# A change to a kernel

A Trainium2 kernel in Tile for eight cores. Each change is traced through the code before it is run; then its result is given, and at the end why.

## The inputs

From the reference program:

~~~python
D_MODEL = 1024
BATCH = 1
SEQ = 128
DEPTH = 2
DEC_BATCH = 1
DEC_SEQ = 1024
PAST_LEN = 256
GRID_W = 64
N_MIXERS = 2
N_HYENA = (DEPTH + 1) // 2
N_MLA = DEPTH // 2
EPS = 1e-6
HY_WIDTH = D_MODEL
SHORT_CONV = 3
FILTER_BANDS = 16
FILTER_EMB = 1 + 2 * FILTER_BANDS
FILTER_HIDDEN = 64
FAST_DECAY_PCT = 0.3
SLOW_DECAY_PCT = 1.5
DECAY_TARGET = 1e-2
N_HEADS = 16
Q_LORA = 384
KV_LORA = 256
QK_NOPE = 64
QK_ROPE = 32
V_HEAD = 64
ROPE_THETA = 10000.0
Q_BLOCK = 128
MLA_IN = Q_LORA + KV_LORA + QK_ROPE + N_HEADS * V_HEAD
kernel_name = 'hybrid_hyena_mla_diffusion_step'
_drawn_inputs = setup_float32
def setup_float32(seed: int = 0) -> dict:
    key = jax.random.key(0)
    ks = iter(jax.random.split(key, 40))
    f32 = jnp.float32
    def nrm(shape, s=1.0):
        return jax.random.normal(next(ks), shape, f32) * s
    D = D_MODEL
    return {
        'x_prompt': nrm((BATCH, SEQ, D)),
        'x_sample': nrm((DEC_BATCH, DEC_SEQ, D)),
        'cache_ckv': nrm((DEC_BATCH, N_MLA, PAST_LEN, KV_LORA)),
        'cache_kpe': nrm((DEC_BATCH, N_MLA, PAST_LEN, QK_ROPE)),
        'c': nrm((DEC_BATCH, D)),
        'c_ctx': nrm((D,)),
        'norm_w': 1.0 + nrm((DEPTH, D), 0.02),
        'ada_w': nrm((DEPTH, D, 3 * D), 0.5 * D ** -0.5),
        'ada_b': nrm((DEPTH, 3 * D), 0.02),
        'hy_w_in': nrm((N_HYENA, D, 4 * HY_WIDTH), D ** -0.5),
        'hy_conv_w': nrm((N_HYENA, SHORT_CONV, 3 * HY_WIDTH), 0.5),
        'hy_conv_b': nrm((N_HYENA, 3 * HY_WIDTH), 0.02),
        'hy_f_w1': nrm((N_HYENA, FILTER_EMB, FILTER_HIDDEN), FILTER_EMB ** -0.5),
        'hy_f_b1': nrm((N_HYENA, FILTER_HIDDEN), 0.02),
        'hy_f_freq': 1.0 + nrm((N_HYENA, FILTER_HIDDEN), 0.1),
        'hy_f_w2': nrm((N_HYENA, FILTER_HIDDEN, FILTER_HIDDEN), FILTER_HIDDEN ** -0.5),
        'hy_f_b2': nrm((N_HYENA, FILTER_HIDDEN), 0.02),
        'hy_f_w3': nrm((N_HYENA, FILTER_HIDDEN, 2 * HY_WIDTH), FILTER_HIDDEN ** -0.5),
        'hy_f_bias': nrm((N_HYENA, HY_WIDTH), 0.1),
        'hy_w_out': nrm((N_HYENA, HY_WIDTH, D), HY_WIDTH ** -0.5),
        'mla_w_in': nrm((N_MLA, D, MLA_IN), D ** -0.5),
        'mla_q_norm': 1.0 + nrm((N_MLA, Q_LORA), 0.02),
        'mla_w_qb': nrm((N_MLA, Q_LORA, N_HEADS * (QK_NOPE + QK_ROPE)), Q_LORA ** -0.5),
        'mla_kv_norm': 1.0 + nrm((N_MLA, KV_LORA), 0.02),
        'mla_w_kvb': nrm((N_MLA, KV_LORA, N_HEADS * (QK_NOPE + V_HEAD)), KV_LORA ** -0.5),
        'mla_w_o': nrm((N_MLA, N_HEADS * V_HEAD, D), (N_HEADS * V_HEAD) ** -0.5),
        'final_norm': 1.0 + nrm((D,), 0.02),
    }
def setup_float32(seed=0):
    import zlib
    import numpy as np
    out = dict(_drawn_inputs(seed))
    spreads = {}
    factors = {'cache_ckv': 8.0,
     'cache_kpe': 8.0,
     'norm_w': 2.977,
     'hy_conv_b': 8.0,
     'hy_f_b1': 8.0,
     'hy_f_freq': 8.0,
     'hy_f_b2': 8.0,
     'hy_f_bias': 3.347,
     'mla_q_norm': 8.0,
     'mla_kv_norm': 7.321,
     'final_norm': 7.588}
    for name, (base, spread) in spreads.items():
        noise = np.random.default_rng([zlib.crc32(name.encode()), seed]).standard_normal(out[name].shape)
        drawn = base * np.exp(spread * noise) if base else spread * noise
        out[name] = __import__('jax').numpy.asarray(drawn.astype(out[name].dtype))
    for name, factor in factors.items():
        out[name] = (out[name] * factor).astype(out[name].dtype)
    return out
def setup_inputs():
    return {k: jnp.asarray(v).astype(jnp.bfloat16) for k, v in setup_float32(0).items()}
~~~

## The kernel

This version passes the check below. Parts that the changes do not touch are left out, as marked.

~~~python
import math
import ml_dtypes
import numpy as np
import concourse.bass as bass
from concourse import mybir
from concourse.kernels.custom_comms.operand import get_peer_info
from concourse.libnrt import PhysicalAddress, logical_to_physical_core_id
from concourse.kernels.custom_comms.mesh import tile_mesh_allgather_device, tile_mesh_alltoall_device
AF = mybir.ActivationFunctionType
ALU = mybir.AluOpType
AX = mybir.AxisListType
BF = mybir.dt.bfloat16
H = mybir.dt.float16
F32 = mybir.dt.float32
G8 = [list(range(8))]
# ... lines 16 to 26 left out
def _consts():
# ... lines 28 to 46 left out
    P = np.stack(
        [
            np.cos(angp(k)) / 16.0,
            np.sin(angp(ks)) / 16.0,
            (np.cos(angp(k)) * wp).T,
            (np.sin(angp(ks)) * wp).T,
# ... lines 53 to 62 left out
    P = np.concatenate([P, ex[None]])
# ... lines 64 to 78 left out
    mx = math.log(1e-2) / 0.3
    mn = math.log(1e-2) / 1.5
    d = np.abs(np.linspace(mn, mx, 1024, dtype=np.float32)).reshape(8, 128)
# ... lines 82 to 99 left out
def kernel(tc, ins, outs):
    nc = tc.nc
    V, S, T, P = nc.vector, nc.scalar, nc.tensor, nc.gpsimd
# ... lines 103 to 108 left out
    with tc.sbuf_pool(name="main", bufs=1) as sb:
        def tl(shape, dt, name):
            return sb.tile(shape, dt, name=name)
        s1cm = tc.sbuf_pool(name="ph1", bufs=1)
        s1 = s1cm.__enter__()
        adaw = [s1.tile([128, 8, 384], BF, name="adaw%d" % l) for l in range(2)]
        small = tl([38, 128], BF, "small")
        small2 = tl([17, 128], BF, "small2")
        IB = tl([128, 2, 128], BF, "IB")
        PT = tl([128, 9, 128], H, "PT")
        IH = tl([128, 128], H, "IH")
# ... lines 120 to 130 left out
        xoA = s1.tile([80, 1024], BF, name="xoA", tag="xoA")
        xoB = s1.tile([64, 1024], BF, name="xoB", tag="xoB")
        coT = tl([128, 144], F32, "coT")
        wqb = tl([128, 3, 192], BF, "wqb")
        wkv = tl([128, 2, 256], BF, "wkv")
# ... lines 136 to 142 stand in the diff
            nc.sync.dma_start(out=xoB[:], in_=ins["x_sample"][0][c64b, :])
            for t_ in range(2):
                nc.sync.dma_start(
                    out=coT[64 + 32 * t_ : 96 + 32 * t_], in_=C["CO"][bass.ds(pid, 1), :, t_, :].rearrange("a p t -> (a p) t")
                )
# ... lines 148 to 151 left out
        def tab(nm):
            t_ = s1.tile([128, 4, 4, 512], H, name=nm, tag="tab", bufs=2)
            nc.sync.dma_start(out=t_[:], in_=C[nm][:])
# ... lines 155 to 157 left out
        man.__enter__()
# ... lines 159 to 174 left out
        ident = IH[:]
        altc, sgn = PT[:, 8, 0:1], PT[0:1, 8, :]
        rows = {"c": 0, "ab": 16, "nw": 22, "qn": 38, "kn": 41, "cw0": 43, "cw1": 46, "cw2": 49, "cb": 52}
        vecs = tl([128, 55], F32, "vecs")
        vec = lambda key, j=0: vecs[:, rows[key] + j : rows[key] + j + 1]
        epsc = tl([128, 1], F32, "epsc")
        V.memset(epsc[:], EPS)
        mhalf = tl([128, 1], F32, "mhalf")
        V.memset(mhalf[:], -0.5)
        e0 = tl([1, 128], H, "e0")
        V.memset(e0[:], 0.0)
        V.memset(e0[0:1, 0:1], 16.0)
        x1T = tl([128, 8, 144], H, "x1T")
        mods = tl([128, 2, 2, 24], F32, "mods")
        A = tl([128, 2, 2, 8], F32, "A")
        rcv = tl([128, 8, 144], H, "rcv")
        snd = tl([128, 8, 144], H, "snd")
        xoT = tl([128, 8, 144], BF, "xoT")
        big = tl([128, 4, 8, 144], H, "big")
        with tc.psum_pool(name="ps1", bufs=8) as ps:
            def pb(shape, dt, name):
                return ps.tile(shape, dt, name=name, tag="b")
            pv = pb([128, 38], BF, "pv")
            T.transpose(pv[:], small[:], identb[0:38, 0:38])
            V.tensor_copy(out=vecs[:, 0:38], in_=pv[:])
            sc = tl([128, 8, 2], H, "sc")
            S.activation(
                sc[:].rearrange("p k c -> p c k"), vecs[:, 0:16].rearrange("p (c k) -> p c k", c=2), AF.Silu
            )
            def ada_mine(l):
                pa = pb([128, 3, 2], F32, "pa")
                for b in range(3):
                    for k in range(8):
                        T.matmul(
                            pa[:, b, :], lhsT=adaw[l][:, k, b * 128 : (b + 1) * 128], rhs=sc[:, k, :],
                            start=(k == 0), stop=(k == 7),
                        )
                am = tl([128, 3, 2], F32, "am%d" % l)
# ... lines 213 to 215 left out
            ag = [tl([128, 8, 6], F32, "ag%d" % l) for l in range(2)]
# ... lines 217 to 220 left out
            def ada_mods(l):
                agv = ag[l][:].rearrange("p r (b c) -> p r b c", b=3)
                for cnd in range(2):
# ... lines 224 to 226 left out
                    V.scalar_tensor_tensor(
                        out=A[:, l, cnd, :], in0=mods[:, l, cnd, 8:16], scalar=1.0,
                        in1=vecs[:, rows["nw"] + 8 * l : rows["nw"] + 8 * l + 8], op0=ALU.add, op1=ALU.mult,
                    )
            zc = [(0, 512), (512, 512), (1024, 128)]
            ss = tl([128, 9], F32, "ss")
            rr = tl([128, 9], F32, "rr")
            hT = s1.tile([128, 8, 1152], H, name="hT", tag="hT")
            fv = tl([64, 8], F32, "fv")
# ... lines 236 to 242 left out
            nrm = tl([128, 6], F32, "nrm")
            xh, pxs = {}, {}
            def sq(a):
                jk = s1.tile([128, 1024], BF, name="jk", bufs=1)
                S.activation(jk[:], xr(a), AF.Square, scale=1.0 / 32, accum_out=ss[:, a : a + 1])
                P.tensor_tensor(out=ss[:, a : a + 1], in0=ss[:, a : a + 1], in1=epsc[:], op=ALU.add)
                P.tensor_tensor(out=rr[:, a : a + 1], in0=ss[:, a : a + 1], in1=mhalf[:], op=ALU.pow)
            def nt(a):
                xh[a] = s1.tile([128, 1024], H, name="xh", bufs=2)
                V.tensor_scalar(xh[a][:], xr(a), rr[:, a : a + 1], None, op0=ALU.mult)
                pxs[a] = pb([128, 8, 128], H, "px")
                for k in range(8):
                    T.transpose(pxs[a][:, k, :], xh[a][:, k * 128 : (k + 1) * 128], ident)
# ... lines 256 to 267 left out
            def La(i, b):
                o, w = zc[i]
                S.activation(hd[:, o : o + w], pf[i][:, 0:w], AF.Identity, scale=fv[:, 3:4], bias=fv[:, b : b + 1])
# ... lines 271 to 274 left out
            def L1s(i):
                o, w = zc[i]
                S.activation(nn[:, o : o + w], hd[:, o : o + w], AF.Sin, scale=6.283185)
                S.activation(hq[:, 0, o : o + w], hd[:, o : o + w], AF.Sin, scale=6.283185)
# ... lines 279 to 281 left out
            def L2s(i):
                o, w = zc[i]
                S.activation(h2[:, o : o + w], hd[:, o : o + w], AF.Sin, scale=6.283185)
# ... lines 285 to 288 left out
            def hhv(h, i):
                o, w = zc[i]
                oo = o if o < 1024 else 1028
                V.tensor_tensor(out=hh[:, h, oo : oo + w], in0=pf["h", h, i][:, 0:w], in1=dec[:, o : o + w], op=ALU.mult)
            def habs(h):
                jk = s1.tile([128, 1024], BF, name="jk", bufs=1)
                S.activation(jk[:], hh[:, h, 0:1024], AF.Abs, accum_out=nrm[:, h : h + 1])
                jk = s1.tile([128, 1024], BF, name="jk", bufs=1)
                S.activation(jk[:, 0:128], hh[:, h, 1028:1156], AF.Abs, accum_out=nrm[:, 2 + h : 3 + h])
            def hfold(h):
                for j, op in enumerate((ALU.add, ALU.subtract)):
# ... lines 300 to 341 left out
            bias = tl([128, 4], F32, "bias")
# ... lines 343 to 366 left out
            def pev(b, i):
                o, w = zc[i]
                kw = dict(bias=bias[:, b : b + 1]) if o < 1024 else {}
# ... lines 370 to 417 left out
            V.tensor_scalar(nrm[:, 0:4], nrm[:, 0:4], 16.0, None, op0=ALU.mult)
            V.tensor_scalar(nrm[:, 4:6], nrm[:, 1:4:2], -1.0, None, op0=ALU.mult)
            dg = s1.tile([128, 6, 128], H, name="dg")
            for i in range(6):
                V.tensor_scalar(dg[:, i, :], ident, nrm[:, i : i + 1], None, op0=ALU.mult)
# ... lines 423 to 432 left out
            for i in range(4):
                p = pb([128, 4, 128], F32, "pf")
                for j in range(4):
                    cs_ = slice(j * 128, (j + 1) * 128)
# ... lines 437 to 459 left out
            def spectrum(gs):
                for g, src, par, ri, edge in gs:
                    p = pb([128, 4, 128], F32, "pf")
                    for i in range(4):
                        for kt in range(4):
                            T.matmul(
                                p[:, i, :], lhsT=TH[:, g, kt, i * 128 : (i + 1) * 128], rhs=ffT[:, src, kt, :],
                                start=(kt == 0), stop=(kt == 3 and edge is None),
                            )
                        if edge is not None:
# ... lines 470 to 474 left out
            for kt in range(4):
                T.matmul(p[:], lhsT=altc, rhs=ffT[:, 0, kt, :], start=(kt == 0), stop=False)
# ... lines 477 to 480 left out
            for i in range(2):
                p = pb([128, 4, 128], H, "pf")
                for j in range(4):
                    T.transpose(p[:, j, :], uv[:, i, j * 128 : (j + 1) * 128], ident)
# ... lines 485 to 487 left out
            T.transpose(p[:], z[:, 1026:1154], ident)
# ... lines 489 to 504 left out
            P.tensor_tensor(out=Yp[:, 2, :], in0=Zp[:, 0, :], in1=Hp[:, 0, :], op=ALU.mult)
            P.tensor_tensor(out=Yp[:, 3, :], in0=Zp[:, 1, :], in1=Hp[:, 1, :], op=ALU.mult)
            P.tensor_tensor(out=Yp[:, 0, :], in0=Yp[:, 2, :], in1=Yp[:, 3, :], op=ALU.subtract)
            P.tensor_tensor(out=Yp[:, 2, :], in0=Zp[:, 0, :], in1=Hp[:, 1, :], op=ALU.mult)
            P.tensor_tensor(out=Yp[:, 3, :], in0=Zp[:, 1, :], in1=Hp[:, 2, :], op=ALU.mult)
# ... lines 510 to 513 left out
            m1 = s1.tile([128, 2, 512], H, name="m1", tag="xh", bufs=2)
            m2 = s1.tile([128, 2, 512], H, name="m2", tag="xh", bufs=2)
            def forward(g, src, par, ri):
                p = pb([128, 4, 128], F32, "pf")
                for i in range(4):
                    for kt in range(4):
                        T.matmul(
                            p[:, i, :], lhsT=TF[:, g, kt, i * 128 : (i + 1) * 128], rhs=uvT[:, src, kt, :],
                            start=(kt == 0), stop=(kt == 3),
                        )
                S.copy(out=ZZ[:, par, ri, :], in_=p[:].rearrange("p i c -> p (i c)"))
            def product(par):
                for ci, m_ in ((0, m1), (1, m2)):
                    h_ = HH[:, par] if (ci == 0 or par == 1) else HB[:]
                    V.tensor_tensor(
                        out=m_[:], in0=h_.rearrange("p r i c -> p r (i c)"),
                        in1=ZZ[:, par, ci, :].unsqueeze(1).to_broadcast([128, 2, 512]), op=ALU.mult,
# ... lines 531 to 539 left out
            for src, n_, o in ((xoA, 80, 0), (xoB, 64, 80)):
                px = pb([128, 8, 80], BF, "px")
                for k in range(8):
                    T.transpose(px[:, k, 0:n_], src[:, k * 128 : (k + 1) * 128], identb[0:n_, 0:n_])
                pxs[o] = px
            V.tensor_tensor(
                out=snd[:, :, 0:16], in0=pyp[:].rearrange("p (r t) -> p r t", r=8),
                in1=sgt[:, 1026:1154].rearrange("p (r t) -> p r t", r=8), op=ALU.mult,
# ... lines 548 to 550 left out
            for j in range(2):
                for dst, (ri, g) in ((pQ, ((1, 1), (0, 2))[j]), (pP, ((0, 0), (1, 3))[j])):
                    for mt in range(4):
                        T.matmul(
                            dst[:], lhsT=YY[:, j, ri, mt, :], rhs=TI[:, g, mt, :],
# ... lines 556 to 560 left out
            for h in range(2):
                yo = yy[:, 0, :] if h == 0 else yy[:, 1, ::-1]
                V.tensor_tensor(out=yo, in0=pP[:], in1=Qs[:], op=(ALU.add, ALU.subtract)[h])
                V.tensor_tensor(
                    out=snd[:, :, 16 + 64 * h : 80 + 64 * h], in0=yy[:, h, :].rearrange("p (r t) -> p r t", r=8),
                    in1=sgt[:, 512 * h : 512 * h + 512].rearrange("p (r t) -> p r t", r=8), op=ALU.mult,
                )
            tile_mesh_alltoall_device(tc, rcv[:], snd[:], replica_groups=G8)
            for src, n_, o in ((xoA, 80, 0), (xoB, 64, 80)):
                V.tensor_copy(out=xoT[:, :, o : o + n_], in_=pxs[o][:, :, 0:n_])
            ada_mods(1)
            for i, (l, c0) in enumerate(((0, 16), (1, None), (1, 0), (1, 16))):
                for cnd, o, w in ((1, 0, 16), (0, 16, 128)):
                    src = A[:, 1, cnd, :] if c0 is None else mods[:, l, cnd, c0 : c0 + 8]
                    (S.copy if i in (2, 3) else V.tensor_copy)(
                        out=big[:, i, :, o : o + w], in_=src.unsqueeze(2).to_broadcast([128, 8, w])
                    )
        s1cm.__exit__(None, None, None)
        latecm = tc.sbuf_pool(name="late", bufs=1)
        late = latecm.__enter__()
# ... lines 581 to 587 stand in the diff
            V.tensor_copy(out=t_, in_=rcv[0:1, 0, 0:1])
        nc.sync.dma_start(out=csT[:], in_=C["CS"][:])
        nc.sync.dma_start(out=wmg[:], in_=ins["mla_w_in"][0][:, 672:1696].rearrange("(k p) n -> p k n", p=128))
        kvg = tl2([128, 8, 3, 144], H, "kvg")
        qg = tl2([128, 8, 3, 144], H, "qg")
        sg2 = tl2([128, 8, 144], H, "sg2")
        groups = ((0, 80), (80, 64))
        gb = tl2([80, 1024], H, "gb")
        gall = tl2([128, 1024], H, "gall")
        x1t = tl2([80, 1024], H, "x1t")
        K = tl2([128, 2, 1408], H, "K")
        Q = tl2([128, 2, 1152], H, "Q")
        VV = tl2([128, 11, 4, 64], H, "VV")
        cT = tl2([128, 2, 256], H, "cT")
        wkn = tl2([128, 2, 128], BF, "wkn")
        wqn = tl2([128, 3, 128], BF, "wqn")
        wqr = tl2([128, 2, 3, 96], BF, "wqr")
        wrk = tl2([128, 8, 64], BF, "wrk")
        kv4 = wmi[:, :, 640:672].rearrange("p k (g t e) -> p k g t e", g=2, t=2)
        wr4 = wrk[:, :, 32:64].rearrange("p k (g t e) -> p k g t e", g=2, t=2)
        P.tensor_copy(out=wrk[:, :, 0:32], in_=wmi[:, :, 640:672])
        for g in range(2):
            P.tensor_scalar(wr4[:, :, g, 0, :], kv4[:, :, g, 1, :], -1.0, None, op0=ALU.mult)
            P.tensor_copy(out=wr4[:, :, g, 1, :], in_=kv4[:, :, g, 0, :])
        f2 = lambda t_: t_[:].rearrange("p s t -> p (s t)")
        f3 = lambda t_: t_[:].rearrange("p r s t -> p r (s t)")
        cccm = tc.collective(replica_groups=G8, shared_outs=[f3(kvg), f3(qg)], sems=2)
        cc = cccm.__enter__()
# ... lines 616 to 623 stand in the diff
            in_=wkv[:].rearrange("p k (h c) -> p k h c", h=2)[:, :, :, 0:64],
        )
        wq4 = wqb[:].rearrange("p k (h c) -> p k h c", h=2)
        P.tensor_copy(out=wqn[:].rearrange("p k (h c) -> p k h c", h=2), in_=wq4[:, :, :, 0:64])
        for h in range(2):
            c0 = 64 - 64 * h
            P.tensor_copy(out=wqr[:, 0, :, c0 : c0 + 32], in_=wq4[:, :, h, 64:96])
            for g in range(2):
                P.tensor_scalar(
                    wqr[:, 1, :, c0 + 16 * g : c0 + 16 * g + 8], wq4[:, :, h, 72 + 16 * g : 80 + 16 * g], -1.0, None,
                    op0=ALU.mult,
                )
                P.tensor_copy(
                    out=wqr[:, 1, :, c0 + 16 * g + 8 : c0 + 16 * g + 16], in_=wq4[:, :, h, 64 + 16 * g : 72 + 16 * g]
                )
        S.preload_act_table_set("natural_log_exp_and_others")
        s2cm = tc.sbuf_pool(name="ph2", bufs=1)
# ... lines 641 to 648 stand in the diff
            for d in range(2):
                T.transpose(p[:, d, a * 128 : (a + 1) * 128], cck[:, a, d * 128 : (d + 1) * 128], identb)
        V.tensor_copy(out=cT[:], in_=p[:])
        p = pb([128, 256], BF, "pt")
        for a in range(2):
            T.transpose(p[64:96, a * 128 : (a + 1) * 128], ckp[:, a, :], identb)
        V.tensor_copy(out=K[64:96, 0, 1024:1280], in_=p[64:96, :])
        V.tensor_copy(out=K[0:32, 1, 1024:1280], in_=p[64:96, :])
# ... lines 657 to 662 left out
        for mp in range(4):
            p = pb([128, 2, 144], F32, "po", "x")
            ms = slice(2 * mp, 2 * mp + 2)
# ... lines 666 to 673 left out
            xg = s2.tile([128, 2, 144], H, name="xg", bufs=2)
            V.tensor_tensor(out=xg[:], in0=p[:], in1=big[:, 0, ms, :], op=ALU.mult)
            V.tensor_tensor(out=x1T[:, ms, :], in0=xg[:], in1=xoT[:, ms, :], op=ALU.add)
            S.activation(sq[:, ms, :], x1T[:, ms, :], AF.Square)
            V.tensor_tensor(out=xa[:, ms, :], in0=x1T[:, ms, :], in1=big[:, 1, ms, :], op=ALU.mult)
        ssum(3)
        def rstd(out, p, n):
            S.activation(out, p, AF.Ln, scale=1.0 / n, bias=epsc[:])
            S.activation(out, out, AF.Exp, scale=-0.5)
        r1 = s2.tile([128, 144], F32, name="r1")
        r1b = s2.tile([128, 144], H, name="r1b")
        S.activation(r1[:], pss[:], AF.Ln, scale=1.0 / 1024, bias=epsc[:])
        S.activation(r1b[:], r1[:], AF.Exp, scale=-0.5)
        h2h = [s2.tile([128, 4, 144], H, name="h2%d" % hf) for hf in range(2)]
        for hf in range(2):
            ms = slice(4 * hf, 4 * hf + 4)
            V.tensor_tensor(
                out=h2h[hf][:], in0=xa[:, ms, :], in1=r1b[:].unsqueeze(1).to_broadcast([128, 4, 144]), op=ALU.mult
# ... lines 692 to 699 left out
        if True:
            lat, rl = {}, {}
            def lat_mm(key, c0, nt, tag):
                lat[key] = pb([128, nt, 144], F32, "po", tag)
                for i in range(nt):
                    mm(lat[key][:, i, :], lambda k: wmi[:, k, c0 + i * 128 : c0 + (i + 1) * 128])
# ... lines 706 to 708 left out
            def lat_norm(key, sq_, nt, out):
                pr = pb([128, 144], F32, "po", "v")
# ... lines 711 to 714 left out
                for i in range(nt):
                    V.scalar_tensor_tensor(
                        out=out[:, i, :], in0=lat[key][:, i, :], scalar=vec(key, i), in1=r[:], op0=ALU.mult, op1=ALU.mult
# ... lines 718 to 722 left out
            p = pb([128, 144], F32, "po", "x")
# ... lines 724 to 726 left out
            V.tensor_tensor(out=k1[64:128], in0=p[64:128], in1=coT[64:128], op=ALU.mult)
            V.tensor_copy(out=minek[64:96, 2, :], in_=k1[96:128])
            V.tensor_tensor(out=minek[64:96, 2, :], in0=k1[64:96], in1=minek[64:96, 2, :], op=ALU.add)
            n0 = cc.remote_dma_broadcast_einops(f3(kvg), f2(minek), remote_sem=cc.sems[0], repeat="R p f -> S p R f")
            cc.wait_inc(cc.sems[1], n1, acquire=[f3(qg)])
            cc.wait_inc(cc.sems[0], n0, acquire=[f3(kvg)])
        cccm.__exit__(None, None, None)
        ya1 = tl2([64, 8, 1024], BF, "ya1")
        for t_ in (wo[0:1, 0, 0:1], fnb[0:1, 0:1]):
            V.tensor_copy(out=t_, in_=minek[0:1, 1, 0:1])
        nc.sync.dma_start(out=wo[:], in_=ins["mla_w_o"][0].rearrange("(k p) n -> p k n", p=128))
        nc.sync.dma_start(out=fnb[:], in_=ins["final_norm"][:].partition_broadcast(128))
        gg = s2.tile([128, 8, 144], F32, name="gg")
        tg = s2.tile([128, 8, 144], F32, name="tg")
        def gate(mp):
            p = pb([128, 2, 144], F32, "po", "x")
            for i in range(2):
                m = 2 * mp + i
                mm(p[:, i, :], lambda k: wmg[:, k, m * 128 : (m + 1) * 128])
# ... lines 746 to 756 stand in the diff
                T.matmul(p[0:w, j, :], lhsT=big[:, 3, 4 * h + j, o : o + w], rhs=ident, start=True, stop=True)
            S.copy(out=dst[:, h * 512 : (h + 1) * 512], in_=p[0:w].rearrange("p j c -> p (j c)"))
        def xrow():
            p = pb([128, 8, 128], H, "po", "s")
            for k in range(8):
                T.transpose(p[0:80, k, :], x1T[:, k, 0:80], ident)
            S.copy(out=x1t[:], in_=p[0:80].rearrange("p k c -> p (k c)"))
        wog = late.tile([128, 8, 1024], H, name="wog", tag="wmg")
        def fold(*ks):
            for k in ks:
                P.tensor_tensor(out=wog[:, k, :], in0=wo[:, k, :], in1=gall[:], op=ALU.mult)
        o2 = [tl2([128, 8, w], H, "o2%d" % i) for i, (o, w) in enumerate(groups)]
        s3 = late
        stg = s3.tile([128, 3, 128], H, name="stg")
        def ksl(slot, o, w):
# ... lines 772 to 775 left out
            return stg[:, slot, o - 1280 : o - 1280 + w]
        def kexp(parts, tag):
            p = pb([128, 512], F32, "pt", tag)
            o0 = parts[0][0]
            w0 = sum(w for _, w in parts)
# ... lines 781 to 785 left out
            return p, o0, w0
        def kput(pk, h, eng):
            p, o0, w0 = pk
            r = slice(64 * h, 64 * h + 64)
            if eng is S:
                S.copy(out=K[r, h, o0 : o0 + w0], in_=p[r, 0:w0])
            else:
# ... lines 793 to 802 stand in the diff
            c0, cw = qsl[o]
            p = pb([128, 512], F32, "pt", "x")
            for k in range(3):
                T.matmul(p[:, 0:w], lhsT=wqn[:, k, :], rhs=qg[:, :, k, c0 : c0 + cw], start=(k == 0), stop=(k == 2))
            S.copy(out=Q[0:64, 0, o : o + w], in_=p[0:64, 0:w])
            S.copy(out=Q[64:128, 1, o : o + w], in_=p[64:128, 0:w])
        def qrope(o, w):
            c0, cw = qsl[o]
            for j in range(2 if o < 1024 else 1):
                p = pb([96, 512], F32, "pt", "s")
                for k in range(3):
                    T.matmul(
                        p[:, 0:w], lhsT=wqr[:, j, k, :], rhs=qg[:, :, k, c0 : c0 + cw], start=(k == 0), stop=(k == 2)
                    )
                if o < 1024:
                    V.tensor_tensor(out=qt1[:, j, :], in0=p[:], in1=csT[:, j, o : o + w], op=ALU.mult)
            for h in range(2):
                p0 = 64 - 64 * h
                if o < 1024:
                    (P if o else V).tensor_tensor(
                        out=Q[p0 : p0 + 32, h, o : o + w], in0=qt1[p0 : p0 + 32, 0, :], in1=qt1[p0 : p0 + 32, 1, :],
                        op=ALU.add,
                    )
                else:
                    V.tensor_copy(out=Q[p0 : p0 + 32, h, o : o + w], in_=p[p0 : p0 + 32, 0:w])
        wvv = wkv[:].rearrange("p k (h c) -> p k h c", h=2)
        def vexp(k0):
            kts = list(range(k0, min(k0 + 4, 11)))
            p = pb([128, 4, 2, 64], F32, "pt", "s")
            for i, kt in enumerate(kts):
                for k in range(2):
                    T.matmul(
                        p[:, i], lhsT=ksl(k, kt * 128, 128), rhs=wvv[:, k, :, 64:128], start=(k == 0), stop=(k == 1)
# ... lines 836 to 983 stand in the diff
        yb = [s3.tile([w, 1024], BF, name="y%d" % gi) for gi, (o, w) in enumerate(groups)]
        jk = s3.tile([80, 1024], BF, name="jk")
        x2 = s3.tile([80, 1024], F32, name="x2")
        sts = [s3.tile([w, 2], F32, name="sts%d" % gi) for gi, (o, w) in enumerate(groups)]
# ... lines 988 to 990 left out
        ) as cc:
            def send(gi):
                n = cc.remote_dma_broadcast_einops(r2[gi][:], o2[gi][:], remote_sem=cc.sems[gi], rearrange=a2a)
                cc.wait_inc(cc.sems[gi], n, acquire=[r2[gi][:]])
            def to_first(slot, dst, src):
                for arm in tc.SwitchCoreId([E.Pool], n=256):
# ... lines 997 to 1005 left out
                    if rank == 0:
                        cc.wait_inc(cc.sems[slot], sum(m.bit_count() for m in masks[1:]), acquire=[dst])
                    else:
                        cc.remote_dma(
                            dst[:, rank], src, remote_sem=cc.sems[slot], pid=pas[0].pnc, routing_id=pas[0].rid,
                            dma_engine_mask=masks[rank],
                        )
            def store(*pieces):
                for arm in tc.SwitchCoreId([E.SP], n=256):
                    if arm.logical % 8 == 0:
                        for dst, own, got in pieces:
                            dv = dst.rearrange("(r p) d -> p r d", r=8)
                            nc.sync.dma_start(out=dv[:, 0], in_=own)
                        for dst, own, got in pieces:
                            dv = dst.rearrange("(r p) d -> p r d", r=8)
                            nc.sync.dma_start(out=dv[:, 1:8], in_=got[:, 1:8])
            def ogate(gi):
                o, w = groups[gi]
                V.tensor_tensor(out=og[gi][:], in0=r2[gi][:], in1=sg2[:, :, o : o + w], op=ALU.mult)
            def rms(gi, parts):
                w = groups[gi][1]
                t_ = sts[gi]
                for src, c_, a_ in parts:
                    S.activation(jk[0:w, c_], src, AF.Square, scale=1.0 / 32, accum_out=t_[:, a_ : a_ + 1])
                if len(parts) == 2:
                    V.tensor_tensor(out=t_[:, 0:1], in0=t_[:, 0:1], in1=t_[:, 1:2], op=ALU.add)
                S.activation(t_[:, 0:1], t_[:, 0:1], AF.Ln, bias=epsc[0:w])
                S.activation(t_[:, 1:2], t_[:, 0:1], AF.Exp, scale=-0.5)
            w0 = groups[0][1]
            pf0 = s3.tile([80, 1024], H, name="pf0", tag="pf")
# ... lines 1036 to 1042 stand in the diff
                c_ = slice(n_ * 512, (n_ + 1) * 512)
                V.tensor_tensor(out=x2[:, c_], in0=pw[n_][:], in1=gb[:, c_], op=ALU.mult)
                V.tensor_tensor(out=x2[:, c_], in0=x2[:, c_], in1=x1t[:, c_], op=ALU.add)
            def states():
                for d, (slot, cw) in enumerate(((0, 128), (1, 128), (2, 32))):
                    p0 = 64 if slot == 2 else 0
                    p = pb([128, 128], H, "pt")
                    T.transpose(p[:, 0:cw], stg[p0 : p0 + cw, slot, :], ident[p0 : p0 + cw, p0 : p0 + cw])
                    sto = s3.tile([128, 128], BF, name="sto%d" % d)
                    V.tensor_copy(out=sto[:, 0:cw], in_=p[:, 0:cw])
                    if slot < 2:
# ... lines 1054 to 1077 stand in the diff
            t0_norm()
            to_first(2, ya[0], yb[0][:])
# ... lines 1080 to 1086 stand in the diff
                (outs[1][0][0:512, :], yb[0][16:80, :], ya[0][16:80]), (outs[0][0], yb[0][0:16, :], ya[0][0:16])
            )
# ... lines 1089 to 1096 stand in the diff
        pscm.__exit__(None, None, None)
        s2cm.__exit__(None, None, None)
        latecm.__exit__(None, None, None)
        man.__exit__(None, None, None)
~~~

## The check

Each version is built for the chip and then run in the instruction-level simulator with its race detector on. The run must end, and the outputs must be finite and agree with the reference within bounds. A version can fail by a data race, a semaphore race, a deadlock, NaN or inf, wrong values, a read of memory that it has not written, or a refusal by the build. The simulator fills memory that was never written with NaN and refuses most reads of bytes that still belong to an earlier tile. Tile gives a tile its slot at its first write; tiles of one tag take their slots in the order in which the code first writes them, while other ready work may be reordered; a deadlock over slots is found when the kernel is built.

## Change 1, to the kernel above

~~~diff
--- before.py
+++ after.py
@@ -136,7 +136,7 @@
         cck = tl([128, 2, 256], BF, "cck")
         ckp = tl([128, 2, 32], BF, "ckp")
         wout = tl([128, 8, 1024], BF, "wout")
-        wmi = tl([128, 8, 672], BF, "wmi")
+        wmi = sb.tile([128, 8, 672], BF, name="wmi", tag="wmi")
         def late_loads():
             nc.sync.dma_start(out=xoA[16:80, :], in_=ins["x_sample"][0][c64a, :])
             nc.sync.dma_start(out=xoA[0:16, :], in_=ins["x_prompt"][0][c16, :])
@@ -581,7 +581,7 @@
         def tl2(shape, dt, name):
             return late.tile(shape, dt, name=name)
         wmg = late.tile([128, 8, 1024], BF, name="wmg", tag="wmg")
-        csT = tl2([96, 2, 1024], F32, "csT")
+        csT = late.tile([96, 2, 1024], F32, name="csT", tag="csT")
         wo = tl2([128, 8, 1024], BF, "wo")
         fnb = tl2([128, 1024], BF, "fnb")
         for t_ in (csT[0:1, 0, 0:1], wmg[0:1, 0, 0:1]):
@@ -616,8 +616,6 @@
         P.memset(VV[:, :, 1:3, :], 1.0)
         P.memset(K[32:64, 1, :], 0.0)
         P.memset(Q[32:64, 1, :], 0.0)
-        P.memset(K[96:97, 0, :], 16.0)
-        P.memset(K[32:33, 1, :], 16.0)
         P.memset(wqr[:, :, :, 32:64], 0.0)
         P.tensor_copy(
             out=wkn[:].rearrange("p k (h c) -> p k h c", h=2),
@@ -641,8 +639,11 @@
         s2 = s2cm.__enter__()
         pscm = tc.psum_pool(name="ps2", bufs=1)
         ps = pscm.__enter__()
+        ps3 = []
         BUFS = {"s": 3, "x": 3, "v": 2}
         def pb(shape, dt, name, tag="s"):
+            if ps3:
+                return ps3[0].tile(shape, dt, name=name, tag="v" if tag == "v" else "g", bufs=2 if tag == "v" else 1)
             return ps.tile(shape, dt, name=name, tag=tag, bufs=BUFS[tag])
         p = pb([128, 2, 256], BF, "pt")
         for a in range(2):
@@ -746,11 +747,10 @@
             S.copy(out=gg[:, 2 * mp : 2 * mp + 2, :], in_=p[:])
         def gate_max():
             P.tensor_scalar(tg[:], gg[:], -80.0, None, op0=ALU.max)
-        def gate_fin():
-            S.activation(tg[:], tg[:], AF.Exp, scale=-1.0)
-            S.activation(tg[:], tg[:], AF.Ln, bias=1.0)
-            S.activation(tg[:], tg[:], AF.Exp, scale=-1.0)
-            P.tensor_tensor(out=sg2[:], in0=tg[:], in1=gg[:], op=ALU.mult)
+        def gate_fin(i):
+            S.activation(tg[:], tg[:], AF.Ln if i == 1 else AF.Exp, **(dict(bias=1.0) if i == 1 else dict(scale=-1.0)))
+            if i == 2:
+                P.tensor_tensor(out=sg2[:], in0=tg[:], in1=gg[:], op=ALU.mult)
         def grow(dst, o, w, h):
             p = pb([128, 4, 128], F32, "po", "s")
             for j in range(4):
@@ -793,10 +793,11 @@
                 V.tensor_copy(out=K[r, h, o0 : o0 + w0], in_=p[r, 0:w0])
         def krope(h):
             p0 = 64 - 64 * h
-            V.tensor_copy(
+            E_ = P if h else V
+            E_.tensor_copy(
                 out=K[p0 : p0 + 32, h, 0:1024].rearrange("p (r t) -> p r t", r=8), in_=kvg[64:96, :, 2, 16:144]
             )
-            V.tensor_copy(out=K[p0 : p0 + 32, h, 1280:1408], in_=stg[64:96, 2, :])
+            E_.tensor_copy(out=K[p0 : p0 + 32, h, 1280:1408], in_=stg[64:96, 2, :])
         qt1 = s2.tile([96, 2, 512], H, name="qt1")
         qsl = {0: (16, 64), 512: (80, 64), 1024: (0, 16)}
         def qexp(o, w):
@@ -836,148 +837,122 @@
                     )
             S.copy(out=VV[:, k0 : k0 + len(kts), 0:4:3, :], in_=p[:, 0 : len(kts)])
         scale = 1.0 / math.sqrt(96.0)
-        mx = s3.tile([128, 3, 18], F32, name="mx")
-        nm = s3.tile([128, 18], H, name="nm")
-        KQ = [(0, 97, 96), (0, 128, 32)]
-        def rowmax_steps(h, qts):
-            steps = []
-            lo, hi = (0, 96) if h == 0 else (0, 128)
-            i0 = h * 9 + qts[0]
-            n_ = len(qts)
-            if qts[0] == 8:
-                def go():
-                    p = pb([128, 128], F32, "pc")
-                    T.matmul(p[:], lhsT=Q[lo:hi, h, 1024:1152], rhs=K[lo:hi, h, 1280:1408], start=True, stop=True)
-                    V.tensor_reduce(mx[:, 0, i0 : i0 + 1], p[:], AX.X, ALU.max)
-                steps.append(go)
+        mx = s3.tile([128, 18], F32, name="mx")
+        nm = s3.tile([128, 18], F32, name="nm")
+        KQ = [(0, 96), (0, 128)]
+        KEYS = [((0, 512), (512, 512), (1024, 256)), ((0, 256), (256, 512), (768, 512))]
+        tiles = [(h, 4 * g + j) for g in range(2) for h in range(2) for j in range(4)]
+        tiles.insert(8, None)
+        col = lambda i: i if i < 9 else i + 1
+        blkpo = {}
+        def qk(i):
+            o = 1280 * (i % 2)
+            if tiles[i] is None:
+                for h in range(2):
+                    lo, hi = KQ[h]
+                    T.matmul(
+                        scp[:, o + 128 * h : o + 128 * h + 128], lhsT=Q[lo:hi, h, 1024:1152], rhs=K[lo:hi, h, 1280:1408],
+                        start=True, stop=True,
+                    )
+                return
+            h, qt = tiles[i]
+            lo, hi = KQ[h]
+            for k0, kw in KEYS[i % 2]:
+                T.matmul(
+                    scp[:, o + k0 : o + k0 + kw], lhsT=Q[lo:hi, h, qt * 128 : (qt + 1) * 128], rhs=K[lo:hi, h, k0 : k0 + kw],
+                    start=True, stop=True,
+                )
+        def soft(i):
+            o = 1280 * (i % 2)
+            c = col(i)
+            n_, w = (2, 128) if tiles[i] is None else (1, 1280)
+            V.tensor_reduce(
+                mx[:, c : c + n_], scp[:, o : o + n_ * w].rearrange("p (n w) -> p n w", n=n_), AX.X, ALU.max
+            )
+            V.tensor_scalar(nm[:, c : c + n_], mx[:, c : c + n_], -scale, None, op0=ALU.mult)
+            pieces = [(j * w, w, c + j) for j in range(n_)] if n_ == 2 else [(k0, kw, c) for k0, kw in ((0, 768), (768, 512))]
+            for k0, kw, cc_ in pieces:
+                S.activation(
+                    eS[:, i % 3, k0 : k0 + kw], scp[:, o + k0 : o + k0 + kw], AF.Exp, scale=scale, bias=nm[:, cc_ : cc_ + 1]
+                )
+            nb = n_ * w // 128
+            nc.sync.dma_start_transpose(out=eT[:, i % 4, 0:nb, :], in_=eS[:, i % 3, 0 : n_ * w])
+        def norm(po, c0, h, q0, qw):
+            n0, d0 = (0, 64) if h == 0 else (64, 0)
+            den = s3.tile([128, 512], F32, name="den", tag="den", bufs=2)
+            S.activation(den[n0 : n0 + 64, 0:qw], po[d0 : d0 + 64, c0 : c0 + qw], AF.Ln)
+            S.activation(den[n0 : n0 + 64, 0:qw], den[n0 : n0 + 64, 0:qw], AF.Exp, scale=-1.0)
+            if q0 == 1024:
+                dst = o2[0][:, :, 0:16]
+            elif q0 < 512:
+                dst = o2[0][:, q0 // 64 : (q0 + qw) // 64, 16:80]
             else:
-                for j, qt in enumerate(qts):
-                    for half in range(2):
-                        def go(qt=qt, i=h * 9 + qt, half=half):
-                            p = pb([128, 512], F32, "ps")
-                            T.matmul(
-                                p[:], lhsT=Q[lo:hi, h, qt * 128 : (qt + 1) * 128],
-                                rhs=K[lo:hi, h, 512 * half : 512 * half + 512], start=True, stop=True,
-                            )
-                            V.tensor_reduce(mx[:, half, i : i + 1], p[:], AX.X, ALU.max)
-                        steps.append(go)
-                    if j % 2 == 1:
-                        def go2(qt=qt, i=h * 9 + qt):
-                            p = pb([128, 2, 256], F32, "pc")
-                            for jj in range(2):
-                                q_ = qt - 1 + jj
-                                T.matmul(
-                                    p[:, jj, :], lhsT=Q[lo:hi, h, q_ * 128 : (q_ + 1) * 128],
-                                    rhs=K[lo:hi, h, 1024:1280], start=True, stop=True,
-                                )
-                            V.tensor_reduce(mx[:, 2, i - 1 : i + 1], p[:], AX.X, ALU.max)
-                        steps.append(go2)
-            def put_a():
-                if qts[0] != 8:
-                    for a in (1, 2):
-                        V.tensor_tensor(
-                            out=mx[:, 0, i0 : i0 + n_], in0=mx[:, 0, i0 : i0 + n_], in1=mx[:, a, i0 : i0 + n_], op=ALU.max
-                        )
-                V.tensor_scalar(nm[:, i0 : i0 + n_], mx[:, 0, i0 : i0 + n_], -1.0 / 16, None, op0=ALU.mult)
-            def put_b():
-                p = pb([128, 512], H, "pc")
-                r = KQ[h][2]
-                for j in range(n_):
-                    T.transpose(p[r : r + 1, j * 128 : (j + 1) * 128], nm[:, i0 + j : i0 + j + 1], ident)
-                V.tensor_copy(
-                    out=Q[r : r + 1, h, qts[0] * 128 : qts[0] * 128 + 128 * n_], in_=p[r : r + 1, 0 : 128 * n_]
-                )
-            return steps + [put_a, put_b]
-        pend = []
-        def pv_step():
-            blk, j, e = pend.pop(0)
-            h, q0, qw, kts = blk["h"], blk["q0"], blk["qw"], blk["kts"]
+                dst = o2[1][:, (q0 - 512) // 64 : (q0 - 512 + qw) // 64, :]
+            nr = qw // dst.shape[2]
+            V.tensor_tensor(
+                out=dst[n0 : n0 + 64], in0=po[n0 : n0 + 64, c0 : c0 + qw].rearrange("p (r t) -> p r t", r=nr),
+                in1=den[n0 : n0 + 64, 0:qw].rearrange("p (r t) -> p r t", r=nr), op=ALU.mult,
+            )
+        def pv(i):
+            if tiles[i] is None:
+                po = pb([128, 256], F32, "pv", "v")
+                for h in range(2):
+                    T.matmul(
+                        po[:, 128 * h : 128 * h + 128], lhsT=VV[:, 10, 2 * h : 2 * h + 2, :], rhs=eT[:, i % 4, h, :],
+                        start=True, stop=True,
+                    )
+                return lambda: [norm(po, 128 * h, h, 1024, 128) for h in range(2)]
+            h, qt = tiles[i]
+            j = qt % 4
             if j == 0:
-                blk["po"] = pb([128, 512], F32, "pv", "v")
-            po = blk["po"]
-            T.matmul(
-                po[:, 0:qw], lhsT=VV[:, kts[j], 2 * h : 2 * h + 2, :], rhs=e[:, 0:qw],
-                start=(j == 0), stop=(j == len(kts) - 1),
-            )
-            if j == len(kts) - 1:
-                n0, d0 = (0, 64) if h == 0 else (64, 0)
-                den = s3.tile([128, 512], F32, name="den", tag="den", bufs=2)
-                S.activation(den[n0 : n0 + 64, 0:qw], po[d0 : d0 + 64, 0:qw], AF.Ln)
-                S.activation(den[n0 : n0 + 64, 0:qw], den[n0 : n0 + 64, 0:qw], AF.Exp, scale=-1.0)
-                if q0 == 1024:
-                    dst = o2[0][:, :, 0:16]
-                elif q0 < 512:
-                    dst = o2[0][:, q0 // 64 : (q0 + qw) // 64, 16:80]
-                else:
-                    dst = o2[1][:, (q0 - 512) // 64 : (q0 - 512 + qw) // 64, :]
-                nr = qw // dst.shape[2]
-                V.tensor_tensor(
-                    out=dst[n0 : n0 + 64], in0=po[n0 : n0 + 64, 0:qw].rearrange("p (r t) -> p r t", r=nr),
-                    in1=den[n0 : n0 + 64, 0:qw].rearrange("p (r t) -> p r t", r=nr), op=ALU.mult,
-                )
-        def attend(h, q0, qw, kts, side, burst=0):
-            lo, hi, _ = KQ[h]
-            blk = dict(h=h, q0=q0, qw=qw, kts=kts)
-            for j, kt in enumerate(kts):
-                p = pb([128, 512], F32, "px", "x")
+                blkpo[h, qt // 4] = pb([128, 512], F32, "pv", "v")
+            po = blkpo[h, qt // 4]
+            for kt in range(10):
                 T.matmul(
-                    p[:, 0:qw], lhsT=K[lo:hi, h, kt * 128 : (kt + 1) * 128], rhs=Q[lo:hi, h, q0 : q0 + qw],
-                    start=True, stop=True,
-                )
-                e = s3.tile([128, 512], H, name="e", tag="e", bufs=4)
-                S.activation(e[:, 0:qw], p[:, 0:qw], AF.Exp, scale=scale)
-                pend.append((blk, j, e))
-                if len(pend) > 2:
-                    pv_step()
-                for _ in range(2 if j < burst else 1):
-                    if side:
-                        side.pop(0)()
-            while side:
-                side.pop(0)()
-        def drain():
-            while pend:
-                pv_step()
+                    po[:, 128 * j : 128 * j + 128], lhsT=VV[:, kt, 2 * h : 2 * h + 2, :], rhs=eT[:, i % 4, kt, :],
+                    start=(kt == 0), stop=(kt == 9),
+                )
+            return (lambda: norm(po, 0, h, 512 * (qt // 4), 512)) if j == 3 else None
+        for o in (0, 512):
+            qexp(o, 512), qrope(o, 512)
         V.tensor_copy(
             out=stg[:].rearrange("p j (r t) -> p j r t", r=8), in_=kvg[:, :, :, 0:16].rearrange("p r j t -> p j r t")
         )
-        krope(0)
-        qexp(0, 512), qrope(0, 512)
+        krope(0), krope(1)
         pk = [kexp(((0, 512),), "x"), kexp(((512, 512),), "x"), kexp(((1024, 256), (1280, 128)), "x")]
         kput(pk[0], 0, S), kput(pk[1], 0, V), kput(pk[2], 0, S)
-        kput(pk[0], 1, S), kput(pk[1], 1, S), kput(pk[2], 1, S)
-        blocks = [(0, [0, 1]), (0, [2, 3]), (1, [0, 1, 2, 3]), (0, [4, 5, 6, 7]), (1, [4, 5, 6, 7])]
-        stp = [rowmax_steps(h, q) for h, q in blocks]
-        fill = [
-            lambda: vexp(0), lambda: gate(0), lambda: vexp(4), lambda: vexp(8), lambda: qexp(1024, 128),
-            lambda: gate(1), lambda: qrope(1024, 128), lambda: gate(2),
-        ]
-        for st in stp[0]:
-            st()
-            if fill:
-                fill.pop(0)()
-        while fill:
-            fill.pop(0)()
-        KT = list(range(10))
-        att = lambda i, side, burst=0: attend(
-            blocks[i][0], blocks[i][1][0] * 128, 128 * len(blocks[i][1]), KT, side, burst
-        )
-        pr_ = [rowmax_steps(h, [8]) for h in range(2)]
-        att(
-            0,
-            [stp[1][0], lambda: krope(1)] + stp[1][1:5] + [lambda: gate(3), gate_max, stp[1][5], lambda: grow(gall, 16, 128, 0)]
-            + pr_[0][:2] + [stp[1][6], lambda: grow(gall, 16, 128, 1)], 6,
-        )
-        att(
-            1,
-            stp[2][:4] + [pr_[0][2], lambda: fold(0, 1)] + stp[2][4:8] + pr_[1][:2] + stp[2][8:11] + [pr_[1][2], stp[2][11]],
-            6,
-        )
-        attend(0, 1024, 128, [10], [])
-        attend(1, 1024, 128, [10], [])
-        att(
-            2,
-            [lambda: qexp(512, 512), lambda: qrope(512, 512), lambda: fold(2, 3, 4, 5, 6, 7), gate_fin] + stp[3], 7,
-        )
+        kput(pk[0], 1, S), kput(pk[1], 1, V), kput(pk[2], 1, S)
+        pscm.__exit__(None, None, None)
+        pscm = tc.psum_pool(name="ps3", bufs=1)
+        ps3.append(pscm.__enter__())
+        scp = ps3[0].tile([128, 2560], F32, name="scp", tag="sc", bufs=1)
+        eS = late.tile([128, 3, 1280], H, name="eS", tag="csT")
+        eT = sb.tile([128, 4, 10, 128], H, name="eT", tag="wmi")
+        LAG = 4
+        sides = {
+            0: [lambda: vexp(0)],
+            1: [lambda: vexp(4)],
+            2: [lambda: vexp(8), lambda: grow(gall, 16, 128, 0)],
+            3: [lambda: qexp(1024, 128), lambda: qrope(1024, 128)],
+            4: [lambda: grow(gall, 16, 128, 1), lambda: gate(0), lambda: fold(0, 1)],
+            5: [lambda: gate(1)],
+            6: [lambda: gate(2)],
+            7: [lambda: gate(3), gate_max, lambda: fold(2, 3, 4, 5)],
+            8: [lambda: gate_fin(0)],
+            9: [lambda: gate_fin(1)],
+            10: [lambda: gate_fin(2), lambda: fold(6, 7)],
+            11: [lambda: grow(gb, 0, 80, 0)],
+            12: [lambda: grow(gb, 0, 80, 1)],
+            13: [xrow],
+        }
+        for i in range(17):
+            qk(i)
+            fin = pv(i - LAG) if i >= LAG else None
+            soft(i)
+            if fin:
+                fin()
+            for f in sides.get(i, ()):
+                f()
         r2 = [s3.tile([128, 8, w], H, name="r2%d" % gi) for gi, (o, w) in enumerate(groups)]
         og = [s3.tile([128, 8, w], H, name="og%d" % gi) for gi, (o, w) in enumerate(groups)]
         ya = [wout[0:80], ya1[:]]
@@ -1036,7 +1011,7 @@
             pw = {}
             def t0_mm(n_):
                 c_ = slice(n_ * 512, (n_ + 1) * 512)
-                pw[n_] = pb([w0, 512], F32, "pw")
+                pw[n_] = pb([w0, 512], F32, "pw", "v")
                 for k in range(8):
                     T.matmul(pw[n_][:], lhsT=og[0][:, k, :], rhs=wo[:, k, c_], start=(k == 0), stop=(k == 7))
             def t0_res(n_):
@@ -1054,24 +1029,26 @@
                         nc.sync.dma_start(out=outs[2][0, 0][:, slot * 128 : (slot + 1) * 128], in_=sto[:])
                     else:
                         nc.sync.dma_start(out=outs[3][0, 0], in_=sto[:, 0:32])
-            att(3, stp[4][:4] + [lambda: send(0)] + stp[4][4:] + [lambda: grow(gb, 0, 80, 0), lambda: grow(gb, 0, 80, 1), xrow], 4)
-            ogate(0)
             def t0_norm():
                 for n_ in range(2):
                     c_ = slice(512 * n_, 512 * n_ + 512)
                     P.tensor_tensor(out=pf0[:, c_], in0=x2[:, c_], in1=fnb[0:w0, c_], op=ALU.mult)
                 rms(0, [(x2[:, 512 * n_ : 512 * n_ + 512], slice(512 * n_, 512 * n_ + 512), n_) for n_ in range(2)])
                 V.tensor_scalar(yb[0][:], pf0[:], sts[0][:, 1:2], None, op0=ALU.mult)
-            att(4, [states], 0)
-            drain()
+            send(0)
+            for i in range(17 - LAG, 17):
+                fin = pv(i)
+            fin()
             send(1)
+            ogate(0)
             t0_mm(0), t0_mm(1)
-            p1 = [pb([64, 512], F32, "pw", "x") for n_ in range(2)]
+            p1 = [scp[0:64, 512 * n_ : 512 * n_ + 512] for n_ in range(2)]
             for k in range(8):
                 T.matmul(
                     p1[k // 4][:, (k % 4) * 128 : (k % 4 + 1) * 128], lhsT=x1T[:, k, 80:144], rhs=ident,
                     start=(k % 4 == 0), stop=False,
                 )
+            states()
             t0_res(0)
             ogate(1)
             t0_res(1)
@@ -1080,7 +1057,7 @@
             for n_ in range(2):
                 for k in range(8):
                     T.matmul(
-                        p1[n_][:], lhsT=og[1][:, k, :], rhs=wog[:, k, n_ * 512 : n_ * 512 + 512],
+                        p1[n_], lhsT=og[1][:, k, :], rhs=wog[:, k, n_ * 512 : n_ * 512 + 512],
                         start=False, stop=(k == 7),
                     )
             store(
@@ -1089,8 +1066,8 @@
             pf1 = s3.tile([64, 1024], H, name="pf1", tag="pf")
             for n_ in range(2):
                 c_ = slice(512 * n_, 512 * n_ + 512)
-                V.tensor_tensor(out=pf1[:, c_], in0=p1[n_][:], in1=fnb[0:64, c_], op=ALU.mult)
-            rms(1, [(p1[n_][:], slice(512 * n_, 512 * n_ + 512), n_) for n_ in range(2)])
+                V.tensor_tensor(out=pf1[:, c_], in0=p1[n_], in1=fnb[0:64, c_], op=ALU.mult)
+            rms(1, [(p1[n_], slice(512 * n_, 512 * n_ + 512), n_) for n_ in range(2)])
             V.tensor_scalar(yb[1][:], pf1[:], sts[1][:, 1:2], None, op0=ALU.mult)
             to_first(3, ya[1], yb[1][:])
             store((outs[1][0][512:1024, :], yb[1][:], ya[1]))
~~~

### Trace

1. The hunks, in order.
- `wmi` gets an explicit tag "wmi" in `sb`; `csT` gets tag "csT" in `late`.
- The two 16.0 memsets of K rows 96 (h=0) and 32 (h=1) go.
- `pb` gains a switch to a second PSUM pool with tags "v" (2 buffers) and "g" (1).
- `gate_fin` is split into three calls.
- `krope(1)` moves to GpSimd.
- Row-max and score blocks become 17 tiles: `scp` [128,2560] F32, `eS` (tag csT), DMA transpose into `eT` (tag wmi), then P·V with a lag of 4.
- The gate, fold and grow calls move to new places.
- `pw` takes tag "v"; `p1` becomes slices of `scp`; `send(0)`, `ogate(0)` and `states` move.

2. Do the reused tags fit? `wmi` is 8*672*2 = 10752 bytes per partition and `eT` is 4*10*128*2 = 10240. `csT` is 2*1024*4 = 8192 and `eS` is 3*1280*2 = 7680. Both new tiles are smaller, and the four 1 KiB `e` buffers disappear, so SBUF does not grow.

3. Are the old tiles finished before the new first writes? `wmi` is read by the `wrk` copies and `lat_mm`, all printed earlier than `soft(0)`; the gates read `wmg`. `csT` is read only under `if o < 1024` in `qrope`, and both such calls now stand before the loop. `qrope(1024, 128)` at trip 3 does not touch it. The slot releases order the Exp and the transpose behind those reads.

4. PSUM count: `scp` is 10240 bytes = 5 banks, "v" 2, "g" 1, total 8. The largest "g" tiles, such as `[128,4,128]` F32, `[96,512]` F32 and `[128,8,128]` H, are each 2048 bytes. The old pool exits before `ps3` opens, and all three `pk` tiles were consumed by the `kput` calls first.

5. Does any score matmul cross a bank? Even trips write columns 0–511, 512–1023 and 1024–1279. Odd trips start at 1280 with a 256-wide piece, 1280–1535, then 1536–2047 and 2048–2559. None crosses. Bank 2 is shared by both halves, so PE writing one half while ScalarE or VectorE reads the other would be a collision. Both halves lie in one tensor, and Tile orders any same-bank pair of two engines within a tensor. A `start=True` there clears written-bits of the other half but not its data, as the Trainium skill's PSUM page states, and each score group is a single matmul, so nothing is lost.

6. Columns of `mx` and `nm`: trips 0–7 use 0–7; trip 8 (None) uses 8 and 9; trips 9–16 use 10–17. That fits 18. At trip 8 the reduce input is [128,2,128], giving two columns, and `nb` = 2; otherwise 1280 columns and `nb` = 10. The bias is an F32 [128,1] column, legal for ScalarE.

7. Do the ring slots agree? Trip 0 writes `eS[0]`, `eT[0]`; trip 4 runs `pv(0)`, which reads `eT[:, 0]`, before `soft(4)` rewrites `eT[:, 0]`. Trip 16 runs `pv(12)` on slot 0, then `soft(16)` writes slot 0; the tail handles 13–16 in slots 1, 2, 3, 0. `eS` slot 0 is rewritten at trip 3 behind the tracked read of transpose 0.

8. Is the transpose legal? fp16 is 2 bytes, 128 partitions, destination SBUF, offsets in multiples of 2560 bytes and issued from SP, so it meets the listed constraints. All the printed transposes are on one queue, and Tile serializes them against remote sends. Block kt holds keys by queries, which matches `lhsT=VV[:, kt, ...]` with K = keys. The exact 3-D form that the builder wants is not printed.

9. P·V: tiles 0–3 are h=0 queries 0–3, then h=1, then None, then h=0 queries 4–7, then h=1. Each j finishes its ten-matmul group before j+1 starts in the same bank, so the clearing start cannot harm it. `norm` runs after j=3: trips 7, 11 and 16, with the prompt at 12, and the last in the tail. The third "v" tile (trip 12) needs the first released by the `norm` at trip 7; the fourth (trip 13) needs the second, released at trip 11. No cycle. The tail's `fin` is that of tile 16, j=3, so the call is not on None.

10. `norm` shapes: q0=0 gives `o2[0][:, 0:8, 16:80]`, nr=8; q0=512 gives `o2[1]`, nr=8; q0=1024 gives 16 wide, nr=8. `send(0)` comes after trips 7, 11 and 12, so every part of `o2[0]` is written.

11. Do the removed K rows leave unwritten operands? h=0 now contracts 0:96: rows 0–63 from `kput`/`qexp`, 64–95 from `krope`, `qrope` and the cache copy. h=1 contracts 0:128, with rows 32–63 zeroed in K and Q by the kept memsets. The old code put the negated maximum in Q row 32; that write is gone, so the row remains zero. The maximum now enters by the bias, over all 1280 keys, so exponents are at most about 1 and the denominator is near 1 or more.

12. `wog` shares tag "wmg" with `wmg`. `fold(0, 1)` at trip 4 first writes `wog`, yet gates 1–3 at trips 5–7 still read `wmg`. Can this deadlock? The write must wait for the release of `wmg`, which depends on gate(3). Gates need PE, a "g" bank and `S.copy`; none needs Pool, gate inputs `wmg` and the normed activations exist, and `wog` is read only at the end. `gate_max` sits on Pool but follows gate(3). So the fold merely waits until after gate(3). The grows for `gall` (trips 2 and 4) precede the first fold. Indices 0–7 are all folded by trip 10.

13. `krope(1)` on GpSimd reads `kvg[64:96]` and `stg[64:96]` and writes `K[0:32, 1]`: SBUF only, so PSUM is not involved. The input and output partitions differ, 64 against 0. The Trainium skill says each core serves its native 16 partitions for ordinary work, and does not say that an operand start shift is refused. The read of `stg` follows the VectorE write through tracked dependencies. This remains open as a legality risk.

14. `gate_fin(0..2)` runs Exp scale −1, Ln bias 1, Exp scale −1, then the multiply, the same as before, after `gate_max`. `sg2` is complete before `ogate(0)`.

15. Tail: `pw` takes two "v" buffers after the last norms. `p1` occupies columns 0–511 and 512–1023 of `scp`, banks 0 and 1, after the reads of trips 15 and 16. Start at k=0 and k=4 clears the bank on the two quadrants used; later `start=False` writes overwrite or add as intended, and no other matmul enters those banks. `states` uses "g" and `stg`, both ready.

16. Weighing: no certain fault emerged. The riskiest points are the GpSimd partition shift, the early `wog` write, closed by gates not needing Pool, and the shared bank 2, closed by same-tensor bank ordering. The forecast is a pass, with a build refusal as the main alternative.

Verdict before the run: it passes the check (chance of passing: 73 in 100).

### Result

The version passed the check.

## Why change 1 passed

A near version read memory that it had not written, or went out of bounds:

~~~text
concourse.bass_interp.WorkerFailure: Worker process crashed during simulation: 1 (exit code 1), 2 (exit code 1), 3 (exit code 1), 4 (exit code 1), 5 (exit code 1), 6 (exit code 1), 7 (exit code 1), 8 (exit code 1)
Worker 1 raised RuntimeError: Attempt to read data for sbuf tensor stg_1364 (id: 147) accessed memory that's potentially conflicting with
- TH_238 (line 153, id: 58)
(The other workers' errors are in this exception's `raised`, and on stderr.)
~~~

From that version to this one:

~~~diff
--- before.py
+++ after.py
@@ -902,7 +902,5 @@
                         start=True, stop=True,
                     )
-                for h in range(2):
-                    norm(po, 128 * h, h, 1024, 128)
-                return
+                return lambda: [norm(po, 128 * h, h, 1024, 128) for h in range(2)]
             h, qt = tiles[i]
             j = qt % 4
@@ -915,13 +913,11 @@
                     start=(kt == 0), stop=(kt == 9),
                 )
-            if j == 3:
-                norm(po, 0, h, 512 * (qt // 4), 512)
+            return (lambda: norm(po, 0, h, 512 * (qt // 4), 512)) if j == 3 else None
         for o in (0, 512):
             qexp(o, 512), qrope(o, 512)
-        krope(0)
-        P.tensor_copy(
+        V.tensor_copy(
             out=stg[:].rearrange("p j (r t) -> p j r t", r=8), in_=kvg[:, :, :, 0:16].rearrange("p r j t -> p j r t")
         )
-        krope(1)
+        krope(0), krope(1)
         pk = [kexp(((0, 512),), "x"), kexp(((512, 512),), "x"), kexp(((1024, 256), (1280, 128)), "x")]
         kput(pk[0], 0, S), kput(pk[1], 0, V), kput(pk[2], 0, S)
@@ -952,7 +948,8 @@
         for i in range(17):
             qk(i)
+            fin = pv(i - LAG) if i >= LAG else None
             soft(i)
-            if i >= LAG:
-                pv(i - LAG)
+            if fin:
+                fin()
             for f in sides.get(i, ()):
                 f()
@@ -1041,5 +1038,6 @@
             send(0)
             for i in range(17 - LAG, 17):
-                pv(i)
+                fin = pv(i)
+            fin()
             send(1)
             ogate(0)
~~~

The riskiest place is the read of `stg` in `krope`, which copies `in_=stg[64:96, 2, :]` into `K[p0 : p0 + 32, h, 1280:1408]`. `stg` is filled only by the copy from `kvg[:, :, :, 0:16]`. In this version that copy, `V.tensor_copy(out=stg[:]...`, stands before `krope(0), krope(1)`, so both reads find a written tile. Tile orders the Pool read of `krope(1)` behind the VectorE write, and `ksl` and `states` come later still.

The near version called `krope(0)` first, then filled `stg` with a `P.tensor_copy`, then called `krope(1)`. So `krope(0)` read `stg` before any write. The message reports a read of `stg_1364` whose memory potentially conflicts with `TH_238`. The reading instruction is not named, but the VectorE copy in `krope(0)` is the one printed read of `stg` placed before its fill.

The deciding rule is the check's: Tile gives a tile its slot at its first write, and most reads of bytes still belonging to an earlier tile are refused, as this one was. The order protected the passing kernel too, where the `stg` copy preceded `krope(0)`. The other hunks move the P·V matmuls ahead of `soft` in the loop and leave `norm` behind it, where it already stood; they do not touch a read of `stg`. What the fill's engine alone would do is not run.

On a chip. No chip run of this version is shown, and a pass in the simulator leaves that open.

The trace in hindsight. The forecast was right. Step 13 came nearest: "The read of `stg` follows the VectorE write"; it checked this only for `krope(1)`, and no step followed `krope(0)`.
False words: step 5, "Even trips write columns 0–511, 512–1023 and 1024–1279": trip 8 writes only 0–255. Step 11, "over all 1280 keys": trip 8 takes 128; and "exponents are at most about 1": the Exp argument is at most about 0, its result about 1. Step 15's "after the reads of trips 15 and 16" is true of the order, but only trip 16 matters there: trip 15 uses columns 1280–2559, so banks 0 and 1 were last read by trip 16.
The pass settles, for the checker, the Pool partition shift, the early `fold(0, 1)` and the transpose form, which step 8 left as not printed.

To carry over. When a change reorders helper calls around the copy that first fills a tile, check that every helper reading that tile, on each engine, stands after that copy.
